# A change to a kernel

A Trainium2 kernel in Tile. Each change is traced through the code before it is run; then its result is given, and at the end why.

## The inputs

From the reference program:

~~~python
D_MODEL = 1024
BATCH = 1
SEQ = 256
DEPTH = 2
N_A_LAYERS = DEPTH // 2
N_B_LAYERS = DEPTH - N_A_LAYERS
M_HEADS = 4
M_DV = D_MODEL // M_HEADS
M_DK = M_DV // 2
M_CHUNK = 64
GATE_CAP = 15.0
M_QK_W = M_HEADS * M_DK
M_V_W = M_HEADS * M_DV
M_IN_COLS = 2 * M_QK_W + 2 * M_V_W + 2 * M_HEADS
M_SPLITS = [M_QK_W, 2 * M_QK_W, 2 * M_QK_W + M_V_W, 2 * M_QK_W + 2 * M_V_W, 2 * M_QK_W + 2 * M_V_W + M_HEADS]
A_HEAD_DIM = 64
A_Q_HEADS = D_MODEL // A_HEAD_DIM
A_KV_HEADS = 4
A_GROUP = A_Q_HEADS // A_KV_HEADS
WINDOW = 128
ROPE_DIM = A_HEAD_DIM // 4
ROPE_THETA = 500000.0
D_FF = 4 * D_MODEL
PLE_DIM = 256
LN_EPS = 1e-5
DEEPNORM_ALPHA = (2 * DEPTH) ** 0.25
DEEPNORM_BETA = (8 * DEPTH) ** -0.25
DEPTH_2 = 1
HEAD_DIM = 64
N_HEADS_NSA = 8
N_KV_NSA = 2
GROUP_NSA = N_HEADS_NSA // N_KV_NSA
N_HEADS_FOX = 8
MIX_WIDTH = (N_HEADS_NSA + N_HEADS_FOX) * HEAD_DIM
NSA_Q_W = N_HEADS_NSA * HEAD_DIM
NSA_KV_W = N_KV_NSA * HEAD_DIM
FOX_W = N_HEADS_FOX * HEAD_DIM
D_PLE = 256
def setup_inputs(seed=0):
    out = dict(first_inputs(seed))
    for name, value in second_inputs(seed + 1).items():
        if name != "x":
            out[name + "_2"] = value
    return out
def setup_inputs(seed=0):
    import zlib
    import numpy as np
    out = dict(_drawn_inputs(seed))
    spreads = {}
    factors = {'a_b_igate': 58.458,
     'a_head_norm_g': 8.0,
     'kv_b': 4.555,
     'b_b_q': 8.0,
     'b_sinks': 8.0,
     'ple_b_gate': 8.0,
     'ffn1_norm_2': 2.808,
     'q_norm_nsa_2': 4.938,
     'k_norm_cmp_2': 30.547,
     'k_norm_slc_2': 8.0,
     'k_norm_win_2': 8.0,
     'cmp_pos_k_2': 8.0,
     'cmp_pos_v_2': 25.809,
     'q_norm_fox_2': 4.44,
     'k_norm_fox_2': 3.766,
     'ffn2_norm_2': 4.224,
     'ple_gate_norm_2': 28.662,
     'ple_norm_2': 12.147,
     'out_norm_nsa_2': 3.624,
     'out_norm_fox_2': 3.8}
    for name, (base, spread) in spreads.items():
        noise = np.random.default_rng([zlib.crc32(name.encode()), seed]).standard_normal(out[name].shape)
        drawn = base * np.exp(spread * noise) if base else spread * noise
        out[name] = jnp.asarray(drawn.astype(out[name].dtype))
    for name, factor in factors.items():
        out[name] = (out[name] * factor).astype(out[name].dtype)
    return out
~~~

## The kernel

This version passes the check below. Parts that the changes do not touch are left out, as marked.

~~~python
import heapq
import math
from contextlib import ExitStack, contextmanager
from itertools import chain
import numpy as np
import concourse.bass as bass
import concourse.tile as tile
from concourse import mybir
from concourse._compat import with_exitstack
F32 = mybir.dt.float32
F32R = mybir.dt.float32r
BF16 = mybir.dt.bfloat16
# ... lines 13 to 16 left out
PSUM = bass.MemoryType.PSUM
SBUF = bass.MemoryType.SB
P = 128
D = 1024
S = 256
# ... lines 22 to 25 left out
RMS_EPS = 1e-6
ALPHA = (2 * 2) ** 0.25
DK = 128
TAIL = 3
C_ID, C_PRV, C_CAU, C_MT = 0, 128, 256, 384
C_INV = 512
C_CS2 = 528
C_CMN = 592
C_CM1 = 624
C_REP = 656
C_BLK = 784
C_SEL = 792
C_PAIR = 794
C_GRP = 798
C_W = 800
def _tables():
    t = np.zeros((P, C_W), np.float32)
    r = np.arange(P)
    t[:, C_ID:C_ID + P] = np.eye(P)
    t[:, C_CAU:C_CAU + P] = np.where(r[None, :] <= r[:, None], 0.0, NEG)
    t[:, C_PRV:C_PRV + P] = np.where(r[None, :] > r[:, None], 0.0, NEG)
    t[:, C_MT:C_MT + P] = np.where(r[:, None] <= r[None, :], 0.0, -NEG)
    half = np.arange(8, dtype=np.float32)
    inv1 = np.power(np.float32(500000.0), -half * np.float32(2.0 / 16)).astype(np.float32)
    t[:, C_INV:C_INV + 16] = np.tile(inv1, 2)[None, :]
    inv2 = np.power(np.float32(500000.0), -np.arange(0, 16, 2, dtype=np.float32) / np.float32(16)).astype(np.float32)
    for k in range(NT):
        pos = (k * P + r).astype(np.float32)
        ang = pos[:, None] * inv2[None, :]
        t[:, C_CS2 + 16 * k:C_CS2 + 16 * k + 16] = np.tile(np.cos(ang), 2)
        t[:, C_CS2 + 32 + 16 * k:C_CS2 + 48 + 16 * k] = np.tile(np.sin(ang), 2)
        ok = (16 * np.arange(16)[None, :] + 31 <= (k * P + r)[:, None]) & (np.arange(16)[None, :] < 15)
        t[:, C_CMN + 16 * k:C_CMN + 16 * k + 16] = np.where(ok, 0.0, NEG)
        t[:, C_CM1 + 16 * k:C_CM1 + 16 * k + 16] = ok
    gn, hn = np.arange(32), np.arange(P)
    t[:32, C_REP:C_REP + P] = (gn[:, None] % 16 == hn[None, :] % 16) & (gn[:, None] // 16 == hn[None, :] // 64)
    t[:, C_BLK:C_BLK + 8] = (r[:, None] // 16) == np.arange(8)[None, :]
    row = (r % 64)[:, None]
    t[:, C_SEL:C_SEL + 2] = (row < 8) & (row % 2 == np.arange(2)[None, :])
    t[:, C_PAIR:C_PAIR + 4] = (row < 8) & (row // 2 == np.arange(4)[None, :])
    t[:, C_GRP:C_GRP + 2] = (r[:, None] // 16) == np.arange(2)[None, :]
    return t
class _Engine:
    def __init__(self, sched, key, eng):
        self._s, self._key, self._eng = sched, key, eng
    def __getattr__(self, method):
        return lambda *a, **k: self._s.record(self._key, self._eng, method, a, k)
class _Op:
    __slots__ = ("eng", "call", "cost", "seq", "prio", "need", "users", "ready", "tiles", "table", "end", "dma", "alts", "cols")
# ... lines 75 to 80 stand in the diff
    WINDOW = 900
    STEAL = 1500.0
    TICK = 10240 / 3
    SWITCH = 1500.0
    def __init__(self, tc):
        self.tc, nc = tc, tc.nc
        self.ops, self.off = [], 0.0
        self.tensor = _Engine(self, "PE", nc.tensor)
        self.vector = _Engine(self, "DVE", nc.vector)
        self.scalar = _Engine(self, "ACT", nc.scalar)
        self.gpsimd = _Engine(self, "POOL", nc.gpsimd)
        self.sync = _Engine(self, "SP", nc.sync)
        self.tag_of, self.bufs, self.reserve = {}, {}, {}
        self.order = {}
        self.hist = {}
        self.masks = {}
        self.held = None
    def tile(self, pool, shape, dtype, tag, name, bufs, reserve=None):
        t = pool.tile(shape, dtype, tag=tag, name=name, bufs=bufs)
        ap = t[tuple(slice(None) for _ in shape)]
        self.tag_of[ap.name] = tag
        self.bufs[tag], self.reserve[tag] = bufs, reserve
        return ap
    @contextmanager
    def glue(self, cost=None):
        self.held = []
        yield
        calls, self.held = self.held, None
        self.add("PE", calls, cost)
    def parts(self, ap):
        if ap.space == PSUM:
            return (0,)
        pat = ap.ap
        key = (pat, ap.offset)
        if key not in self.masks:
            off = np.array([ap.offset % pat[0][0]])
            for st, n in pat[1:]:
                off = (off[:, None] + st * np.arange(n)[None, :]).reshape(-1)
            self.masks[key] = tuple(np.unique(off // self.GRAIN).tolist())
        return self.masks[key]
    def record(self, eng, obj, method, args, kw):
        if self.held is not None and eng == "PE":
            self.held.append((obj, method, args, kw))
            return None
        return self.add(eng, [(obj, method, args, kw)])
    def add(self, eng, calls, cost=None):
        op = _Op()
        op.eng, op.call, op.seq = eng, calls, len(self.ops)
        op.prio = op.seq
        preds, tiles, read, wrote = set(), [], {}, {}
        for _, _, args, kw in calls:
            out = kw.get("out", args[0] if args else None)
            accum = kw.get("accum_out")
            for a in list(args) + list(kw.values()):
                if not isinstance(a, bass.AP) or a.space not in (PSUM, SBUF):
                    continue
                w = a is out or a is accum
# ... lines 138 to 140 left out
        for name in tiles:
# ... lines 142 to 145 left out
            for p in rd:
                if p in h and h[p][0] is not None:
                    preds.add(h[p][0])
            for p in wr:
                if p in h:
                    if h[p][0] is not None:
                        preds.add(h[p][0])
                    preds.update(h[p][1])
            for p in rd:
                o, r = h.get(p, (None, ()))
                h[p] = (o, r + (op.seq,))
            for p in wr:
                h[p] = (op.seq, ())
        op.tiles, op.need, op.users, op.ready = tiles, len(preds), [], 0.0
        for p in preds:
            self.ops[p].users.append(op.seq)
        op.table, op.dma, op.cols = None, None, 0.0
        op.cost, op.alts = sum(self.cost(op, c) for c in calls), {}
        if cost is not None:
            op.cost = cost
        self.ops.append(op)
        return op
    def also(self, call, key, method, *args, **kw):
        obj = {"DVE": self.vector, "POOL": self.gpsimd, "ACT": self.scalar}[key]._eng
        alt = _Op()
        alt.eng, alt.dma, alt.table, alt.cols = key, None, None, 0.0
        c = (obj, method, args, kw)
        call.alts[key] = ([c], self.cost(alt, c))
    def cost(self, op, call):
        _, method, args, kw = call
        out = kw.get("out", args[0] if args else None)
        size = lambda a: int(np.prod(a.shape[1:]))
        if op.eng == "PE":
            rhs = args[2] if method == "matmul" else args[1]
            n = size(rhs)
            if method == "transpose":
                op.cols += 2 * n * args[1].shape[0] / 128
                return 2.0 + max(n, 64) * 0.84
            passes = 4.0 if rhs.dtype == F32 or (rhs.dtype == F32R and n < 256) else 1.0
            op.cols += n * passes * rhs.shape[0] / 128
            if rhs.dtype == F32:
                n = max(n, size(args[1]))
            return 2.0 + max(n, 32) * passes / 2.4
        if op.eng == "SP":
            op.dma = float(np.prod(out.shape)) * 4.0
            return 450.0
        n = size(out)
        src = [a for a in list(args) + list(kw.values()) if isinstance(a, bass.AP) and a is not out]
        psum = any(a.space == PSUM for a in src)
        if op.eng == "ACT":
            if method == "activation":
                op.table = ACT_SETS.get(args[2].name)
            extra = sum(isinstance(kw.get(k), bass.AP) for k in ("bias", "scale", "accum_out"))
            return n / 1.2 + (51 if psum else 93) + 93 * extra
        if op.eng == "POOL":
            return 230 + 165.0 * n if kw.get("op") == ALU.pow else 100 + (1.8 if method == "tensor_tensor" else 0.9) * n
        if method in ("tensor_reduce", "bn_stats"):
# ... lines 203 to 210 stand in the diff
        for o in ops:
            o.prio = at
            if o.eng == "PE":
                at += o.cost
            o.prio = at if o.eng != "PE" else at - o.cost
        after = {}
        touch = {}
        for o in ops:
            for t in o.tiles:
                if t in self.tag_of:
                    touch.setdefault(t, []).append(o.seq)
        for tag, seq in self.order.items():
            n = self.bufs[tag]
            for i in range(len(seq) - n):
                f = touch[seq[i + n]][0]
                for s in touch[seq[i]]:
                    if s < f:
                        after.setdefault(s, []).append(f)
        for o in reversed(ops):
            if o.eng != "PE" and o.users:
                o.prio = max(ops[u].prio for u in o.users)
# ... lines 232 to 238 stand in the diff
        left = {}
        for o in ops:
            for t in o.tiles:
                if t in self.tag_of:
                    left[t] = left.get(t, 0) + 1
        free = {tag: [0.0] * n for tag, n in self.bufs.items()}
        nxt = {tag: 0 for tag in self.order}
        held = set()
        at_of, need, ahead = {}, {}, {tag: [] for tag in self.order}
        span = {}
        for o in ops:
            for t in o.tiles:
                if t in self.tag_of:
                    span.setdefault(t, [o.seq, o.seq])[1] = o.seq
        for tag, seq in self.order.items():
            live, need[tag] = [], []
            for i, t in enumerate(seq):
                at_of[t] = i
                live = [x for x in live if x >= span[t][0]] + [span[t][1]]
                need[tag].append(len(live))
            if max(need[tag]) > self.bufs[tag]:
                raise RuntimeError(f"{tag}: {max(need[tag])} slots of {self.bufs[tag]} at {seq[need[tag].index(max(need[tag]))]}")
        def fits(tag, ts):
            ms = [at_of[t] for t in ts]
            if len(free[tag]) < len(ms):
                return False
            later = ahead[tag] + ms
            return all(need[tag][i] + sum(h > i for h in later) <= self.bufs[tag] for i in range(nxt[tag], max(ms)))
        engs = ("PE", "ACT", "DVE", "POOL", "SP")
        at = {e: 0.0 for e in engs}
        avail = {e: [] for e in engs}
        future = {e: [] for e in engs}
        blocked = {}
        dma_at, table, order = 0.0, None, []
        tick = [self.TICK, 2.0, 0.0]
        parked, done, front = [], [False] * len(ops), 0
        def push(o):
            if o.seq > front + self.WINDOW:
                heapq.heappush(parked, (o.seq, o.seq))
            else:
                heapq.heappush(future[o.eng], (o.ready, o.prio, o.seq))
        for o in ops:
            if o.need == 0:
                push(o)
        todo = len(ops)
        while todo:
            best = None
            for e in engs:
# ... lines 287 to 292 left out
                if best is None or s < best[0]:
                    best = (s, e)
            if best is None:
                raise RuntimeError("no order found: " + str({t: [ops[s].call[0][1] for _, s in b][:4] for t, b in blocked.items() if b}))
            now, e = best
            thief = None
            for x in ("POOL", "DVE", "ACT"):
                if at[x] > now or avail[x] or future[x] and future[x][0][0] <= now:
                    continue
                for src in ("DVE", "ACT"):
                    if src == x:
                        continue
                    wait = max(0.0, at[src] - now)
                    for p, s in sorted(avail[src]):
                        o = ops[s]
                        wait += o.cost
                        if x in o.alts and o.alts[x][1] + self.STEAL < wait and not any(t in self.tag_of and t not in held for t in o.tiles if t != o.call[0][2][0].name):
                            thief = (x, src, p, s)
# ... lines 311 to 315 left out
            if thief:
                e, src, p, s = thief
                avail[src].remove((p, s))
                heapq.heapify(avail[src])
                ops[s].eng = e
                ops[s].call, ops[s].cost = ops[s].alts[e]
                ops[s].alts = {}
                heapq.heappush(avail[e], (p, s))
            while future[e] and future[e][0][0] <= now:
                _, p, s = heapq.heappop(future[e])
# ... lines 326 to 331 left out
            else:
                _, s = heapq.heappop(avail[e])
# ... lines 334 to 338 left out
            for tag, ts in fresh.items():
                if not fits(tag, ts):
                    heapq.heappush(blocked.setdefault(tag, []), (o.prio, s))
                    ok = False
                    break
                late = max(late, sorted(free[tag])[len(ts) - 1])
            if not ok:
                continue
            if late > now:
                o.ready = late
                push(o)
                continue
            for t in o.tiles:
                tag = self.tag_of.get(t)
                if tag is None or t in held:
                    continue
                free[tag].remove(min(free[tag]))
                held.add(t)
                ahead[tag].append(at_of[t])
                seq = self.order[tag]
                moved = False
                while nxt[tag] < len(seq) and seq[nxt[tag]] in held:
                    nxt[tag] += 1
                    moved = True
                if moved:
                    for _, b in blocked.pop(tag, []):
                        ops[b].ready = max(ops[b].ready, now)
                        push(ops[b])
            cost = o.cost
            if e == "PE":
                while now >= tick[0]:
                    tick = [tick[0] + self.TICK, 1.0 if tick[2] >= 3060 else 2.0, 0.0]
                cost *= tick[1]
                tick[2] += o.cols
            if e == "ACT" and o.table is not None and o.table != table:
                cost += 1280.0
                table = o.table
            end = now + cost
            at[e] = end
            if o.dma is not None:
                dma_at = max(dma_at, now + 100.0) + o.dma / self.DMA_RATE
                end = dma_at + self.DMA_LAT
            o.end = end
            order.append((now, s))
            todo -= 1
            done[s] = True
            while front < len(ops) and done[front]:
                front += 1
            while parked and parked[0][0] <= front + self.WINDOW:
                v = ops[heapq.heappop(parked)[1]]
                v.ready = max(v.ready, now)
# ... lines 390 to 396 stand in the diff
            for t in o.tiles:
                if t in left:
                    left[t] -= 1
                    if left[t] == 0:
                        tag = self.tag_of[t]
                        free[tag].append(end + self.LAT)
                        ahead[tag].remove(at_of[t])
                        for _, b in blocked.pop(tag, []):
                            ops[b].ready = max(ops[b].ready, now)
                            push(ops[b])
        self.makespan = max(o.end for o in ops); print("predicted", self.makespan)
        self.order_list = order
        with self.tc.manual_schedule():
            for _, s in order:
                for obj, method, args, kw in ops[s].call:
                    getattr(obj, method)(*args, **kw)
class XT:
    def __init__(self, hi, lo):
        self.hi, self.lo = hi, lo
    def st(self, k, t):
        c = slice(t * P, (t + 1) * P)
        return self.hi[:, k, c], self.lo[:, k, c]
    def mv(self, k):
        return self.hi[:, k, :], self.lo[:, k, :]
self_end = object()
class Block:
    def __init__(self, ctx, tc, A, out, dbg):
        self.nc, self.A, self.out, self.dbg = Sched(tc), A, out, dbg or {}
        self.n = 0
        pool = lambda name, **kw: ctx.enter_context(tc.tile_pool(name=name, bufs=1, **kw))
        self.cp, self.wp, self.xp, self.sp = pool("cp"), pool("wp"), pool("xp"), pool("sp")
        self.pp = pool("pp", space=PSUM)
    def nm(self, s):
        self.n += 1
        return f"{s}_{self.n}"
    def const(self, w, name, dtype=F32, p=P):
        return self.cp.tile([p, w], dtype, name=name)[:, :]
    def _t(self, pool, w, tag, dtype, bufs, reserve, p=P):
        return self.nc.tile(pool, [p, w], dtype, tag, self.nm(tag), bufs, reserve)
    def nat(self, dtype=F32, w=1024):
        return self._t(self.xp, 1024, "nat", dtype, 9, 2)[:, :w]
    def hT(self, dtype=F32, w=512):
        return self.h2(dtype, w)
    def h2(self, dtype=F32, w=512):
        return self._t(self.xp, 512, "h2", dtype, 14, 3)[:, :w]
    def ps(self):
        return self._t(self.pp, 512, "ps", F32, 8, 2)
    def sm(self, tag, w, dtype=F32, bufs=2, p=P):
        return self._t(self.sp, w, tag, dtype, bufs, None, p)
# ... lines 446 to 450 left out
    def bcast(self, src, w):
        t = self._t(self.xp, 1024, "bc", F32, 2, None)[:, :w]
        self.nc.sync.dma_start(t, src.partition_broadcast(P))
# ... lines 454 to 457 left out
    def wsplit(self, src, hi, lo):
        nc = self.nc
        nc.also(nc.scalar.copy(hi, src), "DVE", "tensor_copy", hi, src)
        b = hi.bitcast(F32)
        nc.also(nc.vector.tensor_sub(lo, src, b), "POOL", "tensor_tensor", lo, src, b, op=ALU.subtract)
    def wload(self, src, na, nb, gain=None):
        nc = self.nc
        per = max(1, 1024 // nb)
        state = []
        def load():
# ... lines 468 to 470 left out
            for v in src if isinstance(src, list) else [src]:
# ... lines 472 to 475 left out
        def get(a):
# ... lines 477 to 480 left out
            if a0 not in parts:
# ... lines 482 to 486 left out
                if gain is None:
                    self.wsplit(raw[:, a0:a0 + m, :], hi, lo)
                for x in range(m if gain is not None else 0):
                    g = gain[:, a0 + x:a0 + x + 1]
                    nc.scalar.activation(hi[:, x, :], raw[:, a0 + x, :], AF.Identity, scale=g)
# ... lines 492 to 496 left out
    def wcols(self, W, c0, n, nk=NKD, per=None, gain=None):
        v = W.rearrange("(k p) n -> p k n", p=P)
        per = per or min(nk, 2048 // n)
        fs = [self.wload(v[:, k0:k0 + min(per, nk - k0), c0:c0 + n], min(per, nk - k0), n, None if gain is None else gain[:, k0:k0 + per])
# ... lines 501 to 521 left out
    def go(*gens):
        for g in gens:
            for _ in g:
                pass
    @staticmethod
    def weave(*pairs):
        live = [[iter(g), n] for g, n in pairs]
        while live:
            for p in list(live):
                for _ in range(p[1]):
                    if next(p[0], self_end) is self_end:
                        live.remove(p)
                        break
    def lin(self, X, t, wf, n, evac):
        ps = self.ps()[:, :n]
        for k in range(NKD):
            self.mb(ps, X.st(k, t), wf(k), k == 0, k == NKD - 1)
            yield
        evac(ps)
    def split(self, src, hi, lo):
        self.nc.scalar.copy(hi, src)
        self.nc.vector.tensor_sub(lo, src, hi.bitcast(F32))
    def to_T(self, src, X, t, k0, nblk):
        c = slice(t * P, (t + 1) * P)
        for b in range(0, nblk, 4):
            m = min(4, nblk - b)
            ps = self.ps()[:, :m * P].rearrange("p (b t) -> p b t", b=m)
            with self.nc.glue():
                for j in range(m):
                    self.nc.tensor.transpose(ps[:, j, :], src[:, (b + j) * P:(b + j + 1) * P], self.ident)
            self.split(ps, X.hi[:, k0 + b:k0 + b + m, c], X.lo[:, k0 + b:k0 + b + m, c])
    def consts(self):
# ... lines 554 to 556 left out
        self.ident = self.tab[:, :P]
# ... lines 558 to 567 left out
    def rsqrt(self, dst, src, w):
        self.nc.gpsimd.tensor_tensor(dst, src, self.nhalf[:, :w], op=ALU.pow)
    def logsig(self, x, dst, w):
        nc = self.nc
        a, e, u, c = (self.sm("lg" + s, 16, bufs=1)[:, :w] for s in "aeuc")
        nc.vector.scalar_tensor_tensor(a, x, -1.0, x, op0=ALU.mult, op1=ALU.max)
        nc.scalar.activation(e, a, AF.Exp, scale=-1.0)
# ... lines 575 to 580 left out
    def layer_norm(self, y, g, b, dst):
        nc = self.nc
        st = self.sm("lnst", 12)[:, :].rearrange("p (a b) -> p a b", a=2)
        mv, rs = self.sm("lnmv", 2), self.sm("lnrs", 1)
# ... lines 585 to 591 left out
    def rms_norm(self, x, g, dst, w=D):
        nc = self.nc
        ss, rs = self.sm("rmss", 1), self.sm("rmrs", 1)
# ... lines 595 to 598 left out
    def proj_ple(self, l, W, res):
        nc = self.nc
        pn, hi, lo = self.h2(), self.h2(F32R), self.h2(F32R)
# ... lines 602 to 606 left out
        for t in range(NT):
            for g in range(2):
                ps = self.ps()
                self.gemm_b(ps, X, t, wf[g], range(2))
                nc.scalar.copy(res[t][:, g * 512:(g + 1) * 512], ps)
                yield
    def ffn(self, X, ups, dn, F, finish):
# ... lines 614 to 618 left out
        def newpair(i):
            hi, lo = self.hT(F32R), self.hT(F32R)
            hTs[i] = XT(*(a[:, :].rearrange("p (k t) -> p k t", k=2) for a in (hi, lo)))
            return hTs[i]
        def act(pss):
            r, h = self.h2(), self.h2()
# ... lines 625 to 631 left out
        def up_b(g0):
            wfs = [self.wcols(W, g0 * 512, 512) for W in ups]
            prs = [newpair(2 * g0 + j) for j in range(2)]
            def run(t):
                pss = [self.ps() for _ in ups]
# ... lines 637 to 642 left out
        def up_a(i):
# ... lines 644 to 655 left out
            nc.scalar.copy(r(pr.hi), h)
            nc.vector.tensor_sub(r(pr.lo), h, r(pr.hi).bitcast(F32))
        runs = [up_b(g) for g in range(nb // 2)]
# ... lines 659 to 661 left out
        accs = [[self.ps() for _ in range(2)] for _ in range(NT)]
# ... lines 663 to 689 left out
    def lin_tiles(self, X, W, groups, evac):
        for i0 in range(0, len(groups), 2):
            gs = groups[i0:i0 + 2]
            wfs = [self.wcols(W, c0, n) for c0, n in gs]
            for t in range(NT):
                for j, (c0, n) in enumerate(gs):
                    yield from self.lin(X, t, wfs[j], n, lambda ps: evac(t, i0 + j, ps))
# ... lines 697 to 712 left out
    def mlstm(self, X, xs, W, b_ig, b_fg, head_g, w_out, finish):
        nc = self.nc
        qk = []
        def qk_proj(i):
# ... lines 717 to 721 left out
            q = self.hT()
            nc.scalar.copy(q, ps)
# ... lines 724 to 727 left out
        gb = self.sm("gb", 8, bufs=1)
# ... lines 729 to 733 left out
        rg = self.h2()[:8, :S]
        nc.scalar.copy(rg, psg[:8, :S])
        psg = self.ps()
        for t in range(NT):
            nc.tensor.transpose(psg[:, t * 8:(t + 1) * 8], rg[:, t * P:(t + 1) * P], self.ident[:8, :8])
        G = self.sm("mlg", 16, bufs=1)
        nc.vector.tensor_add(G.rearrange("p (t c) -> p t c", t=2), psg[:, :16].rearrange("p (t c) -> p t c", t=2),
                             gb[:, None, :].to_broadcast([P, 2, 8]))
        nc.scalar.activation(G, G, AF.Tanh, scale=1.0 / 15.0)
        nc.vector.tensor_scalar_mul(G, G, 15.0)
        LF = self.sm("mllf", 16, bufs=1)
        self.logsig(G, LF, 16)
        psr = self.ps()
        for t in range(NT):
            nc.tensor.transpose(psr[:4, t * P:(t + 1) * P], G[:, t * 8:t * 8 + 4], self.ident)
            nc.tensor.transpose(psr[:4, S + t * P:S + (t + 1) * P], LF[:, t * 8 + 4:t * 8 + 8], self.ident)
        R = self.h2()[:4, :]
# ... lines 751 to 755 left out
        one = self.ones[:4, :]
# ... lines 757 to 761 left out
        m0 = self.sm("m0", 1, bufs=1)[:4, :]
# ... lines 763 to 767 left out
        for i, r in enumerate((c[:, b0], c[:, b1], cx[:, b0], m[:, b0], m[:, b1])):
            nc.tensor.transpose(psc[:, 4 * i:4 * i + 4], r, self.ident[:4, :4])
        cols = self.sm("mcol", 20, bufs=1)
        nc.vector.tensor_copy(cols[:, :12], psc[:, :12])
        nc.scalar.activation(cols[:, 12:20], psc[:, 12:20], AF.Exp, scale=-1.0)
# ... lines 773 to 775 left out
        def score(h):
            pg = self.ps()[:, :384]
            mmul = nc.tensor.matmul
            mmul(pg[:, 0:S], self.ident[:4, h:h + 1].to_broadcast([4, P]), g, start=True, stop=False, skip_group_check=True)
            mmul(pg[:, S:384], self.ident[:4, h:h + 1].to_broadcast([4, P]), g[:, b1], start=False, stop=False, skip_group_check=True)
            mmul(pg[:, 0:P], self.id16, self.mt16, start=False, stop=False, skip_group_check=True)
            mmul(pg[:, S:384], self.id16, self.mt16, start=False, stop=True, skip_group_check=True)
            dm = self.h2()[:, :384]
            for i, cc in enumerate((0, 8, 4)):
                nc.scalar.activation(dm[:, i * P:(i + 1) * P], pg[:, i * P:(i + 1) * P], AF.Exp, scale=-1.0, bias=cols[:, cc + h:cc + h + 1])
# ... lines 786 to 790 left out
            pm = self.hT()[:, :384]
            nc.vector.scalar_tensor_tensor(pm, pss, DK ** -0.5, dm, op0=ALU.mult, op1=ALU.mult)
            Ps.append(pm)
        def all_scores():
            for h in range(4):
                score(h)
                yield
        vs = [self.nat(), self.nat()]
        v = self.lin_tiles(X, W, [(D, 512), (D + 512, 512)], lambda t, i, ps: nc.scalar.copy(vs[t][:, i * 512:(i + 1) * 512], ps))
# ... lines 800 to 802 left out
        def ogate(t, i, ps):
            c = slice(i * 512, (i + 1) * 512)
            og = self.h2()
# ... lines 806 to 816 left out
    def mlstm_read(self, Ps, vs, cols, hz):
# ... lines 818 to 823 left out
        rr = self.sm("mrr", 8, bufs=1)
        dsb = self.sm("mdn", 8, bufs=1)
# ... lines 826 to 828 left out
        nc.vector.reciprocal(rr, rr)
        for t in range(NT):
            st = self.sm("mst", 24)[:, :].rearrange("p (h c) -> p h c", h=4)
            mv = self.sm("mmv", 8)[:, :].rearrange("p (h c) -> p h c", h=4)
            nums = []
            for hp in range(2):
# ... lines 835 to 847 left out
                yield
            r4 = rr[:, 4 * t:4 * t + 4]
            v4 = self.sm("mv4", 4)
# ... lines 851 to 858 left out
            yield
    def out_proj(self, Y, t, wfs, finish):
        pss = [self.ps() for _ in range(2)]
        for k0 in (0, 4):
            for g in range(2):
                for k in range(k0, k0 + 4):
                    self.mb(pss[g], Y.st(k, t), wfs[g](k), k == 0, k == NKD - 1)
                    yield
# ... lines 867 to 869 left out
    def rope(self, x, cos, sin, H):
        nc = self.nc
        x16 = x[:, :, 0:16]
        a = self.sm("rpa", 128)[:, :16 * H].rearrange("p (h c) -> p h c", h=H)
# ... lines 874 to 878 left out
    def rope_tables(self):
        nc = self.nc
        pi = self.sm("rpi", NT, I32, bufs=1)
        nc.sync.dma_start(pi, self.A["positions"].rearrange("o (t p) -> p (o t)", p=P), allow_slow_non_contiguous=True)
        pf = self.sm("rpf", NT, bufs=1)
        nc.vector.tensor_copy(pf, pi)
        ang, k, r = (self.sm("rt" + s, 32, bufs=1) for s in "akr")
# ... lines 886 to 899 left out
        a = self.sm("rta2", 32, bufs=1)
        nc.vector.scalar_tensor_tensor(a, r, -1.0, r, op0=ALU.mult, op1=ALU.max)
        nc.vector.tensor_scalar(a, a, -1.0, math.pi / 2, op0=ALU.mult, op1=ALU.add)
        cos, sin = self.sm("rcos", 32, bufs=1), self.sm("rsin", 32, bufs=1)
# ... lines 904 to 906 left out
    def attend(self, t, q, k, pv, band=False, row=None, sink=None, gate=None):
# ... lines 908 to 911 left out
        for il in ([0, 1, 2, 3],) if t == 0 else ([0, 1], [2, 3]):
            n = len(il)
            sl = lambda a: a.rearrange("p (j i) -> p j i", j=2)[:, :, il[0]:il[0] + n]
            nm, den = sl(self.sm("anm", 8, bufs=4)), sl(self.sm("den", 8, bufs=4))
            banks = [self.ps()[:, :].rearrange("p (n s) -> p n s", n=n) for _ in range(2)]
            with nc.glue():
                for j, ps in enumerate(banks):
# ... lines 919 to 922 left out
                    if row is not None:
                        row(ps, il, j, w)
            with nc.glue():
                for m, i in enumerate(il):
                    for j in range(2):
                        mm(banks[j][:, m, :], q(i, j), k(i, j)[:, 0:w], start=False, stop=m == n - 1, skip_group_check=True)
            yield
            for j in range(2):
                nc.vector.tensor_reduce(nm[:, j, :], banks[j], axis=AX.X, op=ALU.max)
            if sink is None:
# ... lines 933 to 935 left out
            es = [self.h2() for _ in range(2)]
            e3 = [e.rearrange("p (n s) -> p n s", n=n) for e in es]
            for j in range(2):
                for m in range(n):
                    nc.scalar.activation(e3[j][:, m, :], banks[j][:, m, :], AF.Exp, scale=0.125, bias=nm[:, j, m:m + 1], accum_out=den[:, j, m:m + 1])
            if sink is not None:
                sx = sl(self.sm("asx", 8, bufs=4))
                nc.vector.tensor_sub(sx, nm, sl(sink))
                nc.scalar.activation(sx, sx, AF.Exp)
                nc.vector.tensor_add(den, den, sx)
            nc.vector.reciprocal(den, den)
            if gate is not None:
                nc.vector.tensor_mul(den, den, sl(gate))
            eTs = []
            for j in range(2):
# ... lines 951 to 953 left out
                with nc.glue():
                    for x in range(4):
                        nc.tensor.transpose(pt[:, x * P:(x + 1) * P], es[j][:, x * P:(x + 1) * P], self.ident)
                eT = self.h2()
                nc.scalar.copy(eT, pt)
# ... lines 959 to 962 left out
            yield
    def swa(self, X, xs, finish, proj):
# ... lines 965 to 967 left out
        sk = self.sm("sink", H, bufs=1)
# ... lines 969 to 971 left out
        kvn = [self.hT(), self.hT()]
        kT = self.hT()[:, :].rearrange("p (g s) -> p g s", g=2)
        qT = {}
        Y = self.new_xT()
        def do_kv(t, ps):
# ... lines 977 to 979 left out
            for g in range(2):
                nc.tensor.transpose(pt[:, g, :], kvn[t][:, g * P:(g + 1) * P], self.ident)
            nc.scalar.copy(kT[:, :, t * P:(t + 1) * P], pt)
        def do_q(t, g, ps):
            if t == 0:
                qT[g] = [self.hT()[:, :].rearrange("p (i s) -> p i s", i=2) for _ in range(2)]
            q = self.h2()
# ... lines 987 to 990 left out
            for i in range(4):
                nc.tensor.transpose(pt[:, i, :], q[:, i * P:(i + 1) * P], self.ident)
            for j in range(2):
                nc.scalar.copy(qT[g][j][:, :, t * P:(t + 1) * P], pt[:, 2 * j:2 * j + 2, :])
        def att(g, t):
# ... lines 996 to 1000 left out
            yield from self.attend(t, lambda i, j: qT[g][i // 2][64 * j:64 * j + 64, i % 2, t * P:(t + 1) * P],
# ... lines 1002 to 1004 left out
        def both(W, c0, evac):
            w = self.wcols(W, c0, 512)
            for t in range(NT):
                yield from self.lin(X, t, w, 512, lambda ps: evac(t, ps))
# ... lines 1009 to 1019 left out
    def residual_ln(self, xs, g_ap, b_ap, alpha):
        blk, nc = self, self.nc
        class Fin:
            X = None
            out = None
            def __call__(f, t, pss):
                if f.X is None:
# ... lines 1027 to 1037 left out
    def ple1(self, xs, X, l, proj):
# ... lines 1039 to 1041 left out
        def evac(t, i, ps):
            c = slice(i * 512, (i + 1) * 512)
            z = self.h2()
# ... lines 1045 to 1081 left out
    def block2(self, xs):
# ... lines 1083 to 1087 left out
        class Fin:
            def __init__(f, hs, scale, gain):
                f.hs, f.scale, f.gain, f.out, f.X = hs, scale, gain, [], None
            def __call__(f, t, pss):
                h = self.nat()
                for i in range(2):
                    c = slice(i * 512, (i + 1) * 512)
                    prev = f.hs[t][:, c]
                    for ps, scale in pss[i] if isinstance(pss[i], list) else [(pss[i], f.scale)]:
                        nc.vector.scalar_tensor_tensor(h[:, c], ps, scale, prev, op0=ALU.mult, op1=ALU.add)
                        prev = h[:, c]
                f.out.append(h)
                if f.X is None:
# ... lines 1101 to 1109 left out
        for t in range(NT):
            self.dump("h2", t, f2.out[t])
# ... lines 1112 to 1118 left out
        def evac(t, i, ps):
            c = slice(i * 512, (i + 1) * 512)
            z = self.h2()
# ... lines 1122 to 1130 left out
    def head_norm(self, src, H, dst, pairs=False):
        nc = self.nc
        sq = self.h2()[:, :64 * H].rearrange("p (h d) -> p h d", d=64)
        ss = self.sm("hnss", 8)[:, :H]
        nc.scalar.activation(sq, src, AF.Square)
# ... lines 1136 to 1138 left out
        if pairs:
            nc.vector.tensor_mul(dst.rearrange("p (i j) d -> p j i d", j=2), src.rearrange("p (j i) d -> p j i d", j=2),
                                 ss.rearrange("p (j i) -> p j i", j=2)[:, :, :, None].to_broadcast([P, 2, 4, 64]))
        else:
            nc.vector.tensor_mul(dst, src, ss[:, :, None].to_broadcast([P, H, 64]))
    def mixer(self, X, finish, proj):
# ... lines 1145 to 1149 left out
        for i, n in enumerate(("q_norm_nsa_2", "k_norm_slc_2", "k_norm_win_2")):
# ... lines 1151 to 1156 left out
        nc.scalar.copy(sel, self.tab[:, C_SEL:C_SEL + 2])
# ... lines 1158 to 1165 left out
        qT = [self.hT()[:, :].rearrange("p (i s) -> p i s", i=2) for _ in range(2)]
        kT = self.hT()[:, :].rearrange("p (b s) -> p b s", b=2)
        u = [self.nat(), self.nat()]
        gates = [a[:, 768:792].rearrange("p (h b) -> p h b", b=3) for a in u]
        fl = self.sm("flx", 16, bufs=1)
        Y = self.new_xT()
        def to_heads(q, dsts, t, g):
            pt = self.ps()[:, :].rearrange("p (i s) -> p i s", i=4)
            with nc.glue():
                for i in range(4):
                    nc.tensor.transpose(pt[:, i, :], q[:, i * P:(i + 1) * P], self.ident)
            for j in range(2):
                nc.scalar.activation(dsts[j][:, :, t * P:(t + 1) * P], pt[:, 2 * j:2 * j + 2, :], AF.Identity, scale=gcol[:, g:g + 1])
        def to_keys(k, b, t, g):
            pt = self.ps()[:, :P]
            nc.tensor.transpose(pt, k, self.ident)
            nc.scalar.activation(kT[:, b, t * P:(t + 1) * P], pt, AF.Identity, scale=gcol[:, g:g + 1])
        def evac1(t, i, ps):
            if i == 0:
                q = self.h2()
# ... lines 1186 to 1188 left out
            else:
                nc.scalar.copy(u[t][:, 0:512], ps)
# ... lines 1191 to 1195 left out
        def evac3(t, ps):
            nc.scalar.copy(u[t][:, 512:768], ps[:, :256])
            g = u[t][:, 768:792]
            nc.scalar.activation(g, ps[:, 256:280], AF.Exp, scale=-1.0)
            nc.vector.tensor_scalar_add(g, g, 1.0)
            nc.vector.reciprocal(g, g)
# ... lines 1202 to 1206 left out
        def forget_rows():
            lf = self.sm("flg", 16, bufs=1)
            self.logsig(fl, lf, 16)
            x = self.h2()[:, :144]
# ... lines 1211 to 1215 left out
            with nc.glue():
                for t in range(NT):
                    nc.tensor.transpose(psr[:72, t * P:(t + 1) * P], x3[:, t, :], self.ident)
            cum = self.h2()[:72, :]
# ... lines 1220 to 1227 left out
            nc.scalar.copy(R, c4)
            nc.vector.tensor_sub(R[64:72, :, :], c4[64:72, :, :], R[64:72, :, :].bitcast(F32))
            return R
        banks = [self.ps()[:, :].rearrange("p (i s) -> p i s", i=4) for _ in range(NT)]
        tok = lambda t: lambda i, j: qT[i // 2][64 * j:64 * j + 64, i % 2, t * P:(t + 1) * P]
        def nsa(t, br):
            gt = self.sm("sgt", 8)
# ... lines 1235 to 1239 left out
            yield from self.attend(t, tok(t), lambda i, j: kT[64 * j:64 * j + 64, br, :], pv, gate=gt)
        def compressed(t, kcT, vblk):
            op = banks[t]
            sc = self.h2()[:, :P]
# ... lines 1244 to 1251 left out
            yield
            mx, dn = self.sm("cmx", 8), self.sm("cdn", 8)
            nc.vector.tensor_reduce(mx, sc3, axis=AX.X, op=ALU.max)
            nc.vector.tensor_sub(sc3, sc3, mx[:, :, None].to_broadcast([P, 8, 16]))
            nc.scalar.activation(sc, sc, AF.Exp, scale=0.125)
            nc.vector.tensor_reduce(dn, sc3, axis=AX.X, op=ALU.add)
            nc.vector.reciprocal(dn, dn)
# ... lines 1259 to 1262 left out
            nc.tensor.transpose(pt, sc, self.ident)
            scT = self.h2()[:, :P]
            nc.scalar.copy(scT, pt)
# ... lines 1266 to 1268 left out
            yield
            rms[t][0] = to_out(op, t, 0)
        rms = [[None, None], [None, None]]
        def to_out(op, t, k0):
            c = slice(t * P, (t + 1) * P)
            self.split(op, Y.hi[:, k0:k0 + 4, c], Y.lo[:, k0:k0 + 4, c])
            sq = self.h2()
            nc.scalar.activation(sq.rearrange("p (i s) -> p i s", i=4), op, AF.Square)
            ss, rs = self.ps()[:, 0:1], self.sm("mrs", 1, bufs=4)
# ... lines 1278 to 1283 left out
        qf = [self.hT()[:, :].rearrange("p (i s) -> p i s", i=2) for _ in range(2)]
        kf = [self.hT()[:, :].rearrange("p (i s) -> p i s", i=2) for _ in range(2)]
        vf = self.nat()
        def evac_fox(t, dsts, g, ps):
            q = self.h2()
            self.head_norm(hd(ps), 8, hd(q))
            to_heads(q, dsts, t, g)
        def fox(t, R):
# ... lines 1292 to 1295 left out
            def pv(il, b, eT):
                for m, i in enumerate(il):
# ... lines 1298 to 1301 left out
            yield from self.attend(t, lambda i, j: qf[i // 2][64 * j:64 * j + 64, i % 2, c], lambda i, j: kf[i // 2][64 * j:64 * j + 64, i % 2, :],
                                   pv, row=row)
            rms[t][1] = to_out(op, t, 4)
        def out(t, ws):
            pss = [[], []]
            for r in range(2):
                for g in range(2):
                    ps = self.ps()
                    for k in range(4 * r, 4 * r + 4):
                        self.mb(ps, Y.st(k, t), ws[g](k), k == 4 * r, k == 4 * r + 3)
                        yield
                    pss[g].append((ps, rms[t][r]))
            finish(t, pss)
        def both(c0, evac):
            w = self.wcols(W, c0, 512)
            for t in range(NT):
                yield from self.lin(X, t, w, 512, lambda ps: evac(t, ps))
        def small():
            v = W.rearrange("(k p) n -> p k n", p=P)
            w = [self.wload([v[:, k0:k0 + 4, 1024:1304], v[:, k0:k0 + 4, 2840:2848]], 4, 288) for k0 in (0, 4)]
            for t in range(NT):
                yield from self.lin(X, t, lambda k: w[k // 4](k % 4), 288, lambda ps: evac3(t, ps))
        self.go(both(0, lambda t, ps: evac1(t, 0, ps)), small())
        self.weave((both(512, lambda t, ps: evac1(t, 1, ps)), 2), (chain(nsa(0, 1), nsa(1, 1)), 1))
        R = forget_rows()
        self.weave((both(1304, lambda t, ps: evac_fox(t, qf, 3, ps)), 3), (nsa(0, 0), 1))
        self.weave((both(1816, lambda t, ps: evac_fox(t, kf, 4, ps)), 3), (nsa(1, 0), 1))
        res = []
        values = both(2328, lambda t, ps: nc.scalar.copy(vf[:, t * 512:(t + 1) * 512], ps))
        self.weave((values, 1), (self.compress(u, gcm, res), 1))
        self.weave((proj, 2), (fox(0, R), 1))
        self.go(compressed(0, *res))
        ws = [self.wcols(A["w_out_pairs"], g * 512, 512, gain=gcol[:, 5:13]) for g in range(2)]
        self.weave((out(0, ws), 2), (chain(compressed(1, *res), fox(1, R)), 1))
        self.go(out(1, ws))
    def compress(self, u, gcm, res):
        nc, A = self.nc, self.A
        kinds = (("cmp_k_w1_2", "cmp_k_w2_2", "posT_k"), ("cmp_v_w1_2", "cmp_v_w2_2", "posT_v"))
        bs = []
        for kind, (_, _, pn) in enumerate(kinds):
            pos = self.sm("cposT", 16)
            nc.sync.dma_start(pos, A[pn])
            blk = self.h2()[:, :].rearrange("p (j g n) -> p j g n", j=16, g=2)
            nc.gpsimd.memset(blk, 0.0)
            T2 = self.h2()[:, :].rearrange("p (g s) -> p g s", g=2)
            pt = self.ps()[:, :].rearrange("p (g s) -> p g s", g=2)
            for t in range(NT):
                dup = self.sm("cdup", S)[:, :].rearrange("p (g a d) -> p g a d", g=2, a=2)
                nc.vector.tensor_copy(dup, u[t][:, kind * 128:kind * 128 + 128].rearrange("p (g d) -> p g d", g=2)[:, :, None, :].to_broadcast([P, 2, 2, 64]))
                with nc.glue():
                    for g in range(2):
                        nc.tensor.transpose(pt[:, g, t * P:(t + 1) * P], dup[:, g, :, :].rearrange("p a d -> p (a d)"), self.ident)
            nc.vector.tensor_copy(T2[0:64, :, :], pt[0:64, :, :])
            nc.vector.tensor_copy(T2[64:128, :, 0:S - 1], pt[64:128, :, 1:S])
            nc.gpsimd.memset(T2[64:128, :, S - 1:S], 0.0)
            for g in range(2):
                for jh in range(2):
                    sv = T2[:, g, 16 * jh:16 * jh + 240].rearrange("p (n j l) -> p j n l", n=15, l=2)[:, :, :, 0]
                    nc.vector.tensor_add(blk[:, 8 * jh:8 * jh + 8, g, 0:15], sv, pos[:, 8 * jh:8 * jh + 8][:, :, None].to_broadcast([P, 8, 15]))
            bs.append(blk.rearrange("p j g n -> p j (g n)"))
            yield
        hid = self.ps()[:, :256]
        views = [A[k[0]][0].rearrange("(k p) n -> p k n", p=P) for k in kinds]
        for j0 in range(0, 16, 8):
            w1 = []
            for v in views:
                w = self._t(self.wp, 2048, "wr", F32, 3, None).rearrange("p (j n) -> p j n", j=8)
                nc.sync.dma_start(w, v[:, j0:j0 + 8, :])
                w1.append(w)
            for j in range(8):
                with nc.glue(256 * 4 / 2.4 + 50):
                    for kind in range(2):
# ... lines 1374 to 1393 stand in the diff
            with nc.glue():
                for f in range(2):
                    nc.tensor.matmul(ps, hT[:, f, :], w2[:, f, :], start=f == 0, stop=f == 1)
            if kind == 0:
                sq, ss = self.sm("cx", P, bufs=3)[:32, :64], self.sm("cmss", 1)[:32, :]
                nc.scalar.activation(sq, ps, AF.Square, accum_out=ss)
                nc.vector.tensor_scalar(ss, ss, 1.0 / 64, RMS_EPS, op0=ALU.mult, op1=ALU.add)
                nc.gpsimd.tensor_tensor(ss, ss, self.nhalf[:32, 0:1], op=ALU.pow)
                sg = self.sm("cmsg", 2)[:32, :]
                nc.vector.tensor_scalar(sg, self.tab[:32, C_GRP:C_GRP + 2], ss, None, op0=ALU.mult)
                kn = self.sm("cx", P, bufs=3)[:32, :].rearrange("p (a d) -> p a d", a=2)
                for a in range(2):
                    nc.vector.scalar_tensor_tensor(kn[:, a, :], ps, sg[:, a:a + 1], gcm, op0=ALU.mult, op1=ALU.mult)
                pk = self.ps()[:, :32]
                nc.tensor.transpose(pk, kn.rearrange("p a d -> p (a d)"), self.ident[:32, :32])
                kcT = self.sm("kcT", 32, bufs=1)
                nc.scalar.copy(kcT, pk)
                res.append(kcT)
            else:
                vc = self.sm("cx", P, bufs=3)[:32, :64]
                nc.vector.tensor_copy(vc, ps)
                pv = self.ps()[:, :64]
                nc.tensor.matmul(pv, self.tab[:32, C_REP:C_REP + P], vc, start=True, stop=True)
                vb = self.hT()
                nc.vector.tensor_mul(vb[:, :].rearrange("p (i j d) -> p j i d", j=2, d=64), pv[:, None, None, :].to_broadcast([P, 2, 4, 64]),
                                     self.tab[:, C_BLK:C_BLK + 8].rearrange("p (j i) -> p j i", j=2)[:, :, :, None].to_broadcast([P, 2, 4, 64]))
                res.append(vb)
@with_exitstack
def kernel_body(ctx: ExitStack, tc: tile.TileContext, A, out, dbg=None):
    b = Block(ctx, tc, A, out, dbg)
    xs, _ = b.block1()
    b.block2(xs)
    b.nc.run()
_INS = [
    'x', 'positions', 'a_w_in', 'a_b_igate', 'a_b_fgate', 'a_head_norm_g', 'a_w_out', 'kv_w', 'kv_b', 'b_w_q',
    'b_b_q', 'b_sinks', 'b_b_o', 'mix_ln_g', 'mix_ln_b', 'mlp_w_up', 'mlp_w_down', 'mlp_ln_g', 'mlp_ln_b',
    'ple_w_gate', 'ple_b_gate', 'ple_w_proj', 'ffn1_norm_2', 'ffn1_wg_2', 'ffn1_wu_2', 'ffn1_wd_2',
    'mix_norm_2', 'w_in_2', 'b_forget_2', 'q_norm_nsa_2', 'k_norm_cmp_2', 'k_norm_slc_2', 'k_norm_win_2',
    'cmp_k_w1_2', 'cmp_k_w2_2', 'cmp_v_w1_2', 'cmp_v_w2_2',
    'ffn2_norm_2', 'ffn2_wg_2', 'ffn2_wu_2',
    'ffn2_wd_2', 'ple_gate_norm_2', 'ple_w_gate_2', 'ple_w_proj_2', 'ple_norm_2',
]
def _layouts(inputs):
    f = lambda a, k: np.ascontiguousarray(a.reshape(S, k, P).transpose(2, 1, 0).reshape(P, k * S))
    p = [inputs["p"][0, 0], inputs["p"][1, 0], inputs["p_2"][0, 0]]
    g = lambda a: np.ascontiguousarray(a[0].reshape(16, P).T)
    pairs = lambda a: a.reshape((-1, 2, 4, 64) + a.shape[1:]).swapaxes(1, 2).reshape(a.shape)
    w_out = inputs["w_out_2"][0]
    one = np.ones(16, np.float32)
# ... lines 1443 to 1455 left out
def kernel(**inputs):
# ... lines 1457 to 1461 left out
    for name, a in [(n, np.ascontiguousarray(inputs[n])) for n in _INS] + list(_layouts(inputs).items()):
        arrays[f"in_{name}_dram"] = a
        A[name] = nc.dram_tensor(f"in_{name}_dram", a.shape, mybir.dt.from_np(a.dtype), kind="ExternalInput").ap()
    out = nc.dram_tensor("out_0_dram", (1, S, D), F32, kind="ExternalOutput").ap()
# ... lines 1466 to 1469 left out
~~~

## The check

Each version is built for the chip and then run in the instruction-level simulator with its race detector on. The run must end, and the outputs must be finite and agree with the reference within bounds. A version can fail by a data race, a semaphore race, a deadlock, NaN or inf, wrong values, a read of memory that it has not written, or a refusal by the build. The simulator fills memory that was never written with NaN and refuses most reads of bytes that still belong to an earlier tile. Tile gives a tile its slot at its first write; tiles of one tag take their slots in the order in which the code first writes them, while other ready work may be reordered; a deadlock over slots is found when the kernel is built. The race detector takes semaphore waits and drains, with what follows from them, as order. Queue order serves between TensorE's matmuls and transposes, except in the row-tile case below; on another engine it does not order a compute instruction's write after an earlier compute instruction's read, whatever the distance. It also counts as data races, when nothing orders them, two engines on one PSUM bank and 32-partition quadrant, reads included; two matmuls from different row tiles of one tiling mode into one bank and quadrant; and two Pool instructions in which different Q7 cores both read or both write the same 16 partitions, the cores being counted from each operand's start partition. A wait on an engine's compute instruction covers its earlier compute instructions. Most reads of SBUF or PSUM bytes last written under another tensor's name are refused, padding included.

## Change 1, to the kernel above

~~~diff
--- before.py
+++ after.py
@@ -75,6 +75,7 @@
 ACT_SETS = {"Exp": "exp", "Tanh": "exp", "Sigmoid": "sig", "Silu": "silu", "Ln": "ln", "Sin": "trig"}
 class Sched:
     LAT = 200.0
+    SELF = 125.0
     DMA_LAT = 2000.0
     DMA_RATE = 345.0
     GRAIN = 64
@@ -203,8 +204,10 @@
             return size(src[0]) / 0.96 + 68
         if method == "tensor_tensor_scan":
             return 2 * n / 0.96 + 68
+        if method == "reciprocal":
+            return n * 6.7 + 65
         if method in ("tensor_copy", "tensor_scalar", "tensor_scalar_mul", "tensor_scalar_add") and not psum:
-            return n * 0.52 + 65
+            return n * 0.52 + 65 * len(src)
         return n / 0.96 + 68
     def due_times(self):
         ops, at = self.ops, 0.0
@@ -232,7 +235,7 @@
             lat = self.LAT if o.dma is None else self.DMA_LAT + o.dma / self.DMA_RATE
             for u in o.users + after.get(o.seq, []):
                 v = ops[u]
-                o.prio = min(o.prio, v.prio - o.cost - (0.0 if v.eng == o.eng else lat))
+                o.prio = min(o.prio, v.prio - o.cost - (lat if v.eng != o.eng else 0.0 if o.eng == "PE" else self.SELF))
     def run(self):
         ops = self.ops
         self.due_times()
@@ -390,7 +393,8 @@
                 heapq.heappush(future[v.eng], (v.ready, v.prio, v.seq))
             for u in o.users:
                 v = ops[u]
-                v.ready = max(v.ready, end if v.eng == e and o.dma is None else end + self.LAT)
+                lag = self.LAT if v.eng != e or o.dma is not None else 0.0 if e == "PE" else self.SELF
+                v.ready = max(v.ready, end + lag)
                 v.need -= 1
                 if v.need == 0:
                     push(v)
@@ -1374,20 +1378,22 @@
                         nc.tensor.matmul(hid[64 * kind:64 * kind + 32, :], bs[kind][:, j0 + j, :], w1[kind][:, j, :],
                                          start=j0 + j == 0, stop=j0 + j == 15, skip_group_check=True)
                 yield
-        hn, ex = self.h2()[:, :256], self.h2()[:, :256]
+        hn = self.h2()[:, :256]
+        pth = self.ps()[:, :P]
         for kind in range(2):
             r = slice(64 * kind, 64 * kind + 32)
-            nc.scalar.activation(ex[r, :], hid[r, :], AF.Exp, scale=-1.0)
-            nc.vector.tensor_scalar_add(ex[r, :], ex[r, :], 1.0)
-            nc.vector.reciprocal(ex[r, :], ex[r, :])
-            nc.vector.tensor_mul(hn[r, :], hid[r, :], ex[r, :])
-            pth = self.ps()[:, :64]
+            nc.scalar.copy(hn[r, :], hid[r, :])
             with nc.glue():
                 for f in range(2):
-                    nc.tensor.transpose(pth[:, f * 32:(f + 1) * 32], hn[r, f * P:(f + 1) * P], self.ident[r, r])
-            hT = self.sm("chid", 64)
-            nc.vector.tensor_copy(hT, pth)
-            hT = hT.rearrange("p (f c) -> p f c", f=2)
+                    nc.tensor.transpose(pth[:, kind * 64 + f * 32:kind * 64 + (f + 1) * 32], hn[r, f * P:(f + 1) * P], self.ident[r, r])
+        ex, hT2 = self.sm("cex", P, bufs=1), self.sm("chid", P, bufs=1)
+        nc.scalar.activation(ex, pth, AF.Exp, scale=-1.0)
+        nc.vector.tensor_scalar_add(ex, ex, 1.0)
+        nc.vector.reciprocal(ex, ex)
+        nc.vector.tensor_mul(hT2, pth, ex)
+        yield
+        for kind in range(2):
+            hT = hT2[:, kind * 64:kind * 64 + 64].rearrange("p (f c) -> p f c", f=2)
             w2 = self.sm("cx", P, bufs=3)[:, :].rearrange("p (f d) -> p f d", f=2)
             nc.sync.dma_start(w2, A[kinds[kind][1]][0].rearrange("(f p) d -> p f d", p=P))
             ps = self.ps()[:32, :64]
~~~

### Trace

1. The hunks, in order.
- Hunk 1 adds `SELF = 125.0` to `Sched`.
- Hunk 2 adds a cost for `reciprocal` and changes the fixed cost of copies and scalar ops to `65 * len(src)`.
- Hunk 3 uses `SELF` in the priority of an op whose user is on the same non-PE engine.
- Hunk 4 adds `SELF` to the ready time of such a user.
- Hunk 5, in `compress`: `ex` leaves tag `h2`; one `pth` of tag `ps`, `[128, 128]`, replaces one `pth` per kind; `hn` receives a raw copy of `hid`; the gate x/(1+exp(-x)) moves after the transposes, into `cex` (new tag, bufs 1) and `chid` (128 wide, bufs 1, formerly 64 wide, bufs 2); a `yield` is added and the kind loop is split in two.

2. Hunks 1 to 4 touch only `cost`, `prio` and `ready`. `preds`, `need` and `users` are built in `add`, which is unchanged, and a user is still pushed only on `if v.need == 0`. The emitted order may shift, yet it remains an order of the recorded dependencies. In hunk 3 the expression parses as `lat` for different engines, else 0.0 for PE, else `SELF`. `len(src)` is the length of a list and is always defined. Timing estimates change; values do not.

3. The copy `nc.scalar.copy(hn[r, :], hid[r, :])`. Kind 0: `r` = 0:32; kind 1: `r` = 64:96. The matmuls write `hid[64 * kind:64 * kind + 32, :]` over j0+j = 0..15, so both slices are written under the name `hid` before the copy. ScalarE reads PSUM and writes fp32 to SBUF on the same partitions, which is legal. Partitions 32:64 and 96:128 of `hn` stay unwritten; the transposes read only `hn[r, ...]`, so those rows are never touched.

4. The transposes, run by hand, all into the one tile `pth = self.ps()[:, :P]`:
- kind 0, f 0: in `hn[0:32, 0:128]`, `ident[0:32, 0:32]`, out `pth[:, 0:32]`.
- kind 0, f 1: in `hn[0:32, 128:256]`, out `pth[:, 32:64]`.
- kind 1, f 0: in `hn[64:96, 0:128]`, `ident[64:96, 64:96]`, out `pth[:, 64:96]`.
- kind 1, f 1: in `hn[64:96, 128:256]`, out `pth[:, 96:128]`.

Each input is [32, 128] and each output [128, 32]. Together they cover columns 0:128 on all 128 partitions, 512 bytes of one 2 KiB bank. Every byte that `activation(ex, pth, ...)` reads has a writer.

5. Which row tile does each group use? The Trainium skill, "TensorE: Matmul & The Clock Gate", states that a transpose is a matmul and that the row of the tile position comes from the partition where the SBUF operands start. Kind 0 operands start at partition 0 and span 32 rows; kind 1 operands start at partition 64 and span 32 rows. Both outputs span 128 partitions from 0. The two groups thus have the same tile shape, 32 rows by 128 columns, in row tile 0 and row tile 64. In the earlier version `pth = self.ps()[:, :64]` stood inside the kind loop, so each row tile had a PSUM tile of its own. Now both write one bank, in all four quadrants.

6. Do disjoint columns save it? The Trainium skill, "PSUM — Partial Sum Buffer", states that different row tiles may not use one bank at the same time, that software must synchronise them, and that two such writes into one bank and quadrant raise the collision error; it warns to guard by bank and quadrant rather than by address. Columns 0:64 against 64:128 are therefore no separation.

7. Does anything order kind 1's transposes after the completion of kind 0's?
- In `Sched`, `parts` returns `(0,)` for any PSUM operand, so the kind 1 group has the kind 0 group as a predecessor. That fixes emission order only: `run` ends in `getattr(obj, method)(*args, **kw)` and places no wait of its own.
- Both groups are on the TensorE queue. Tile gives two TensorE instructions that write one tile queue order only, and the check does not accept queue order across row tiles of one tiling mode that write one bank and quadrant.
- Through ScalarE: the kind 1 transposes wait for `copy(hn[64:96], hid[64:96])`. That copy reads `hid`, so it waits on the `hid` matmuls, which precede the kind 0 transposes. It writes `hn[64:96]`, while the kind 0 transposes read `hn[0:32]`: different partitions, so no data dependency.
- `Sched.parts` for SBUF takes `ap.offset % pat[0][0]` and ignores partitions. Copy 1 writes grains 0..3 of `hn`, which the kind 0 group reads, so `Sched` emits it after that group. This again is emission order, and a semaphore wait follows only from Tile's own tracking of the accessed bytes, which are disjoint.
- An unrelated ScalarE op from the woven `values` stream could be placed between them and wait on a later PE instruction, which would cover the kind 0 transposes. The two copies are recorded with no `yield` between them, and copy 1 is ready one `LAT` after the short kind 0 group; nothing printed forces such an op into that gap.

No printed line orders the two row tiles on the `pth` bank: a PSUM bank conflict between matmuls.

8. The gate. `activation(ex, pth, Exp, scale=-1.0)` on ScalarE reads `pth` after all four transposes. `tensor_scalar_add` and `reciprocal` work in place on `ex`. `tensor_mul(hT2, pth, ex)` on VectorE has one PSUM input, which is allowed. ScalarE and VectorE both read the `pth` bank, but the multiply depends on `ex`, and through it on the completed activation, so those two reads are ordered. The function is elementwise and commutes with the transpose. The exponent arguments are the same `hid` values as before, so overflow is no more likely.

9. The second loop. Kind 0 takes `hT2[:, 0:64]`, kind 1 `hT2[:, 64:128]`; `hT[:, f, :]` is 32 columns at kind·64 + f·32, matching step 4. The matmul `ps[:32, :64]` = `hT[:, f, :]` [128, 32] against `w2[:, f, :]` [128, 64] is unchanged in shape and meaning.

10. Slots and space. `chid` goes from 2 × 256 to 1 × 512 bytes per partition; `cex` adds 512 bytes, too small for a sum, and the pool total cannot be formed from the printed lines. `compress` is called once in `mixer`, so bufs 1 suffices for both tags. Tag `ps` loses one tile, `h2` loses one. `pth` is live from the first transpose to the multiply, with no `yield` inside; `hid` now ends earlier, at the second copy. The new `yield` lets one `values` step in when `hid` and `pth` are finished, so the count against 8 `ps` slots does not rise there.

11. Weighing. Values, coverage, operand legality and slot counts close in steps 2 to 4 and 8 to 10, and no refusal at build follows from them. The one fault is in steps 5 to 7: row tiles 0 and 64 writing one PSUM tile with only queue order between them. It could be hidden only by an incidental wait in the chosen schedule. The forecast is a data race reported at the first kind 1 transpose into `pth[:, 64:96]`.

Verdict before the run: it fails with a data race (chance of passing: 14 in 100).

### Result

The version failed with a data race.

~~~text
PsumBankConflict: PSUM bank conflict (core 0): PE WRITE(ps_1514_1593) and the earlier PE WRITE(ps_1514_1593) both use PSUM bank 3, partitions 0-31, and nothing orders them: the earlier instruction is PE instruction #5199 and engine PE is only synchronized with PE instructions through #5197. PSUM collision: two Tensor Engine matmuls from different row tiles (stationary operands at SBUF partitions 0 and 64, tiling mode 32x128) write the same PSUM bank quadrant (partitions 0-127 and 0-127) without ordering. The PE array runs different row tiles of one tiling mode concurrently; on trn2 this is NRT error 1004 (PSUM_COLLISION) at 4 or more fp32 columns per matmul and silently wrong sums at 1-2 columns.
Prior Instruction I-8925 :  PE Matmult out=[dt.float32@ps_1514_1593_set+32:[[512, 128], [1, 32]]] in=[dt.float32@tab_70_set:[[800, 32], [1, 32]], dt.float32@h2_1513_1592_set+128:[[512, 32], [1, 128]]] start_tensor_calc=True stop_tensor_calc=True is_transpose=True tile_size=(32, 128) tile_position=(0, 0) 
Current Instruction I-8941 :  PE Matmult wait:S[Activation_49]>=564 out=[dt.float32@ps_1514_1593_set+64:[[512, 128], [1, 32]]] in=[dt.float32@tab_70_set+51264:[[800, 32], [1, 32]], dt.float32@h2_1513_1592_set+32768:[[512, 32], [1, 128]]] start_tensor_calc=True stop_tensor_calc=True is_transpose=True tile_size=(32, 128) tile_position=(64, 0) 
~~~

## Trying a fix

Steps 5 to 7 found this fault. The two instructions are the f 1 transpose of kind 0 (tile_position (0, 0), output offset 32) and the f 0 transpose of kind 1 (tile_position (64, 0), offset 64), both in `pth`, `ps_1514_1593`; each row tile needs its own PSUM tile.

~~~diff
--- before.py
+++ after.py
@@ -1380,5 +1380,5 @@
                 yield
         hn = self.h2()[:, :256]
-        pth = self.ps()[:, :P]
+        pths = [self.ps()[:, :64] for _ in range(2)]
         for kind in range(2):
             r = slice(64 * kind, 64 * kind + 32)
@@ -1386,10 +1386,13 @@
             with nc.glue():
                 for f in range(2):
-                    nc.tensor.transpose(pth[:, kind * 64 + f * 32:kind * 64 + (f + 1) * 32], hn[r, f * P:(f + 1) * P], self.ident[r, r])
+                    nc.tensor.transpose(pths[kind][:, f * 32:(f + 1) * 32], hn[r, f * P:(f + 1) * P], self.ident[r, r])
         ex, hT2 = self.sm("cex", P, bufs=1), self.sm("chid", P, bufs=1)
-        nc.scalar.activation(ex, pth, AF.Exp, scale=-1.0)
+        for kind in range(2):
+            nc.scalar.activation(ex[:, kind * 64:(kind + 1) * 64], pths[kind], AF.Exp, scale=-1.0)
         nc.vector.tensor_scalar_add(ex, ex, 1.0)
         nc.vector.reciprocal(ex, ex)
-        nc.vector.tensor_mul(hT2, pth, ex)
+        for kind in range(2):
+            c = slice(kind * 64, (kind + 1) * 64)
+            nc.vector.tensor_mul(hT2[:, c], pths[kind], ex[:, c])
         yield
         for kind in range(2):
~~~

Two live `ps` tiles occupy different banks, so row tiles 0 and 64 no longer meet. The gate covers the same 128 columns. The cost is one more `ps` slot: two `banks`, `hid`, two `pths` and one from `values` make about 6 of 8. A remaining risk is that the new order from `SELF` exposes a later conflict which the first stop hid. Chance of passing: 85 in 100.

The patched version passed the check.

The run confirms that one PSUM tile per row tile passes the check; the patched version was not run on a chip. The patch cures the fault and gives up the single PSUM tile and single calls for the exponential and multiply. "one from `values`" is false in recorded order: `values` has ended. `hid` also ends at the second copy, before `pths[1]` is first written, so at most 4 of the listed tiles are live together, not 6. The patch adds one `ps` tile, but in recorded order that peak stays at the 4 of change 1 (two `banks`, `hid`, one `pth`), so "one more `ps` slot" is false too. "needs its own PSUM tile" is too strict: a real wait would also serve.

## Why change 1 failed

Different row tiles of one tiling mode must not write one PSUM bank and quadrant without ordering, whatever the columns; the message and the Trainium skill, "PSUM — Partial Sum Buffer", agree. Before the change, `pth = self.ps()[:, :64]` inside the kind loop protected these transposes. By the skill page a chip would be harmed when the writes overlap: these write 32 fp32 columns, above the 4 at which error 1004 is raised.

The trace in hindsight. The forecast of the trace was right. Steps 5 to 7 decided it, and step 11 named the very access. One remark in step 10 is false, though it does not bear on the fault: the new `yield` lets no `values` step in. `values` yields 16 times (2 tiles of 8 steps), while `compress` has yielded 18 times (2 + 16) before it reaches this code, so `values` has already ended. The doubt in step 7 is settled: no incidental wait reached the kind 0 transpose. Step 7's account of `Sched` ordering rested partly on left-out lines of `add`, and step 10 left the space total unformed; the build accepted it. No second fault showed. Steps 8 and 9 were not reached in the failing run; the patched version passed with the same gate function and the same `hT2` slices.

To carry over. When a change merges per-group PSUM tiles into one, check the SBUF start partition of each matmul's or transpose's operands: groups of one tile shape that start in different row tiles and whose outputs share a 32-partition quadrant need separate PSUM banks (as separate live PSUM tiles have), or a wait or an explicit drain between them, even with disjoint columns.
